# A change to a kernel

A Trainium2 kernel in raw Bass. Each change is traced through the code before it is run; then its result is given, and at the end why.

## The inputs

From the reference program:

~~~python
D_MODEL = 1024
BATCH = 1
SEQ = 1024
DEPTH = 2
DEC_BATCH = 8
DEC_SEQ = 4
PAST_LEN = 8192
PAGE_SIZE = 128
N_EVEN = (DEPTH + 1) // 2
N_ODD = DEPTH // 2
MLA_HEADS = 8
MLA_NOPE = 64
MLA_ROPE = 32
MLA_V = 64
MLA_Q_LORA = 384
MLA_KV_LORA = 256
MLA_WIDTH = MLA_HEADS * MLA_V
MLA_SCALE = (MLA_NOPE + MLA_ROPE) ** -0.5
ROPE_THETA = 10000.0
S5_GROUPS = 32
S5_GROUP_CH = 16
S5_STATE = 64
S5_WIDTH = S5_GROUPS * S5_GROUP_CH
NSA_HEADS = 16
NSA_KV_GROUPS = 2
NSA_REP = NSA_HEADS // NSA_KV_GROUPS
NSA_HEAD_DIM = 64
NSA_WIDTH = NSA_HEADS * NSA_HEAD_DIM
NSA_KV_WIDTH = NSA_KV_GROUPS * NSA_HEAD_DIM
NSA_BLOCK = 64
NSA_TOPK = 16
NSA_WINDOW = 512
NSA_QCHUNK = 64
NSA_SCALE = NSA_HEAD_DIM ** -0.5
FORCED_BONUS = float(NSA_REP + 1)
Q_BLOCK = 128
EPS = 1e-6
EVEN_SIZES = (MLA_Q_LORA, MLA_KV_LORA, MLA_ROPE, MLA_WIDTH, S5_WIDTH, S5_WIDTH)
EVEN_IN = sum(EVEN_SIZES)
ODD_SIZES = (NSA_WIDTH,) + (NSA_KV_WIDTH,) * 6 + (3 * NSA_HEADS, NSA_WIDTH)
ODD_IN = sum(ODD_SIZES)
~~~

The reference program's inputs, by name, type and shape:

~~~text
x_prompt: float32 [1, 1024, 1024]
x_sample: float32 [8, 4, 1024]
cache_mla: float32 [1, 640, 128, 288]
state_s5: float32 [1, 8, 32, 64, 2]
cache_nsa_kv: float32 [1, 640, 128, 4, 2, 64]
state_nsa_win: float32 [1, 8, 512, 2, 2, 64]
page_table: int32 [8, 64]
norm_even: float32 [1, 1024]
w_in_even: float32 [1, 1024, 2208]
mla_g_q: float32 [1, 384]
mla_g_kv: float32 [1, 256]
mla_w_uq: float32 [1, 384, 8, 96]
mla_w_uk: float32 [1, 256, 8, 64]
mla_w_uv: float32 [1, 256, 8, 64]
s5_lambda_re: float32 [1, 32, 64]
s5_lambda_im: float32 [1, 32, 64]
s5_log_dt: float32 [1, 32]
s5_b_re: float32 [1, 32, 64, 16]
s5_b_im: float32 [1, 32, 64, 16]
s5_c_re: float32 [1, 32, 16, 64]
s5_c_im: float32 [1, 32, 16, 64]
s5_d: float32 [1, 32, 16]
s5_w_glu: float32 [1, 512, 512]
s5_b_glu: float32 [1, 512]
w_out_even: float32 [1, 1024, 1024]
norm_odd: float32 [1, 1024]
w_in_odd: float32 [1, 1024, 2864]
nsa_pe_k: float32 [1, 64, 64]
nsa_pe_v: float32 [1, 64, 64]
nsa_phi1_k: float32 [1, 4096, 64]
nsa_phi2_k: float32 [1, 64, 64]
nsa_phi1_v: float32 [1, 4096, 64]
nsa_phi2_v: float32 [1, 64, 64]
w_out_odd: float32 [1, 1024, 1024]
norm_final: float32 [1024]
~~~

## The kernel

This version passes the check below. Parts that the changes do not touch are left out, as marked.

~~~python
from contextlib import ExitStack
import numpy as np
import concourse.bass as bass
import concourse.mybir as mybir
F32 = mybir.dt.float32
I32 = mybir.dt.int32
ALU = mybir.AluOpType
ACT = mybir.ActivationFunctionType
AX = mybir.AxisListType.X
ds = bass.ds
P = 128
D_MODEL, SEQ, DB, DT = 1024, 1024, 8, 4
NS = DB * DT
NTOK = SEQ + NS
# ... lines 15 to 21 left out
MH, NOPE, ROPE, MV = 8, 64, 32, 64
QL, KVL = 384, 256
ROW = KVL + ROPE
QD = NOPE + ROPE
MLA_SCALE = QD ** -0.5
LOW = QL + KVL + ROPE
# ... lines 28 to 33 left out
NH, NG, HD = 16, 2, 64
# ... lines 35 to 72 left out
        self.nc, self.c, self.S, self.x, self.h, self.hT, self.st, self.g = nc, c, S, x, h, hT, st, g
# ... lines 74 to 76 left out
        nc, S, st = self.nc, self.S, self.st
# ... lines 78 to 82 left out
        nc, S, st = self.nc, self.S, self.st
# ... lines 84 to 90 left out
        nc, S = self.nc, self.S
        pe.wait_ge(S["rs"], 2)
        for k in range(KD):
            t = nc.tensor.transpose(self.c["bank"][:, k // 4, (k % 4) * n:(k % 4 + 1) * n], self.h[:n, k * P:(k + 1) * P], self.c["ident"][:n, :n])
        t.then_inc(S["T"], 1)
    def turned(self, dve, n):
        nc, S = self.nc, self.S
        dve.wait_ge(S["T"], 1)
        for b in range(2):
            nc.vector.tensor_tensor(self.hT[:, 4 * b:4 * b + 4, :n], self.c["bank"][:, b, :4 * n].rearrange("p (k t) -> p k t", k=4),
                                    self.g[:, 4 * b:4 * b + 4].unsqueeze(2).broadcast_to((P, 4, n)), ALU.mult).then_inc(S["hT"], 1)
    def alone(self, n, src):
        nc, S = self.nc, self.S
# ... lines 104 to 118 left out
def even_projection(nc, a, d, c, act_t):
    zaT, zbT, cqT, ckvT, krT = (act_t[k] for k in ("zaT", "zbT", "cqT", "ckvT", "krT"))
    with ExitStack() as ctx:
# ... lines 122 to 135 left out
        trig = sb("ev_trig", [P, 2, ROPE // 2])
        rt = sb("ev_rt", [P, 4, ROPE // 2])
# ... lines 138 to 140 left out
        S = {n: cleared(nc, ctx, "ev_s_" + n) for n in names}
        bank = c["bank"]
# ... lines 143 to 154 left out
        def tile(n, tok0, prompt, i, following=None):
            with nc.Block() as block:
# ... lines 157 to 185 left out
                def _(pe):
# ... lines 187 to 204 left out
                    t = nc.tensor.transpose(bank[:QD, 2, 2 * n:3 * n], rows[:n, ROW - QD:ROW], c["ident"][:n, :n])
                    t.then_inc(S["T2"], 1)
                @block.vector
                def _(dve):
# ... lines 209 to 219 left out
                    hr = ROPE // 2
                    x1, x2 = low[:n, QL + KVL:QL + KVL + hr], low[:n, QL + KVL + hr:LOW]
                    nc.vector.tensor_tensor(rt[:n, 0], x1, trig[:n, 0], ALU.mult)
                    nc.vector.tensor_tensor(rt[:n, 1], x2, trig[:n, 1], ALU.mult)
                    nc.vector.tensor_tensor(rt[:n, 2], x1, trig[:n, 1], ALU.mult)
                    link(nc.vector.tensor_tensor(rt[:n, 3], x2, trig[:n, 0], ALU.mult))
                    nc.vector.tensor_tensor(rows[:n, KVL:KVL + hr], rt[:n, 0], rt[:n, 1], ALU.subtract)
                    link(nc.vector.tensor_tensor(rows[:n, KVL + hr:ROW], rt[:n, 2], rt[:n, 3], ALU.add))
# ... lines 228 to 243 left out
                    nc.vector.tensor_tensor(cqT[:, :, ds(tok0, n)], bank[:, 7, :3 * n].rearrange("p (k t) -> p k t", k=3),
                                            gq[:].unsqueeze(2).broadcast_to((P, 3, n)), ALU.mult)
                    nc.vector.tensor_copy(ckvT[:, :, ds(tok0, n)], bank[:, 2, :2 * n].rearrange("p (k t) -> p k t", k=2))
                    link(nc.vector.tensor_copy(krT[NOPE:QD, ds(tok0, n)], bank[NOPE:QD, 2, 2 * n:3 * n]))
# ... lines 248 to 254 left out
    bank = c["bank"]
# ... lines 256 to 292 left out
                for b in range(unit["nblk"]):
                    t = nc.tensor.matmul(o_ps(u)[lo:lo + HD], pT[:, u % 2, b * P + lo:b * P + lo + HD], unit["v"](b), start=b == 0, stop=b == unit["nblk"] - 1)
            t.then_inc(S["pv"], 1)
        buf["pe_before"](pe)
        scores(0)
        for u in range(n):
            if ("pe", u) in side:
                side["pe", u](pe)
            if u + 1 < n:
                scores(u + 1)
            values(u)
            if u >= 1:
                weighted(u - 1)
        weighted(n - 1)
    @block.scalar
    def _(act):
        for u in range(n):
            act.wait_ge(S["mx"], u + 1)
            if u >= 2:
                act.wait_ge(S["tr"], u - 1)
                act.wait_ge(S["rd"], u - 1)
            nc.scalar.activation(p[:, u % 2, :width(u)], scores_ps(u)[:, :width(u)], ACT.Exp, bias=nmax[:, u % 2:u % 2 + 1],
                                 accum_out=den[:, u % 2:u % 2 + 1]).then_inc(S["exp"], 1)
            if ("act", u) in side:
                side["act", u](act)
    @block.vector
    def _(dve):
        link = Chain(dve, S["dv"])
        def maximum(u):
            dve.wait_ge(S["sc"], u + 1)
            for lo, m in units[u]["masks"]:
                link(nc.vector.tensor_tensor(scores_ps(u)[:, lo:lo + P], scores_ps(u)[:, lo:lo + P], m, ALU.add))
            nc.vector.tensor_reduce(nmax[:, u % 2:u % 2 + 1], scores_ps(u)[:, :width(u)], AX, ALU.max, negate=True).then_inc(S["mx"], 1)
        def turned(u):
            dve.wait_ge(S["exp"], u + 1)
            if u >= 2:
                dve.wait_ge(S["o"], u - 1)
            nc.vector.reciprocal(rden[:, u % 2:u % 2 + 1], den[:, u % 2:u % 2 + 1]).then_inc(S["rd"], 1)
            dve.wait_ge(S["tr"], u + 1)
            if u >= 2:
                dve.wait_ge(S["pv"], u - 1)
            nc.vector.tensor_copy(pT[:, u % 2, :width(u)], pT_ps[:, :width(u)]).then_inc(S["pT"], 1)
        def out(u):
            dve.wait_ge(S["pv"], u + 1)
            dve.wait_ge(S["rd"], u + 1)
            units[u]["finish"](o_ps(u), rden[:, u % 2:u % 2 + 1], link).then_inc(S["o"], 1)
        buf["dve_before"](dve, link)
        maximum(0)
        for u in range(n):
            if ("dve", u) in side:
                side["dve", u](dve, link)
            if u + 1 < n:
                maximum(u + 1)
            turned(u)
            if u >= 1:
                out(u - 1)
        out(n - 1)
        dve.wait_ge(S["o"], n)
ATT_SEMS = ["qk", "sc", "mx", "exp", "tr", "rd", "pT", "pv", "o", "dv"]
def mla_prompt(nc, a, d, c, act_t):
    cqT, ckvT, krT, oa, qlat, qrope = (act_t[k] for k in ("cqT", "ckvT", "krT", "oa", "qlat", "qrope"))
    bank = c["bank"]
    with ExitStack() as ctx:
        ctx.callback(nc.all_engine_barrier)
        def sb(name, shape):
            return ctx.enter_context(nc.sbuf_tensor(name, shape, F32))
        cosT = sb("mp_cos", [P, NTOK])
        sinT = sb("mp_sin", [P, NTOK])
        rt = sb("mp_rt", [P, 2, 512])
        wq = sb("mp_wq", [P, 3, QD + ROPE])
        wk = sb("mp_wk", [P, 2, NOPE])
        wkT = sb("mp_wkT", [NOPE, 2, P])
        wv = sb("mp_wv", [P, 2, MV])
        qT = sb("mp_qT", [P, NTOK])
        v = sb("mp_v", [P, NTILE, MV])
        buf = {"p": sb("mp_p", [P, 2, SEQ]), "pT": sb("mp_pT", [P, 2, SEQ]), "nmax": sb("mp_nmax", [P, 2]),
               "den": sb("mp_den", [P, 2]), "rden": sb("mp_rden", [P, 2])}
        S = {n: cleared(nc, ctx, "mp_s_" + n) for n in ["tab", "w", "pre", "ev"] + ATT_SEMS}
        half = ROPE // 2
        with nc.Block() as block:
            @block.sync
            def _(sp):
                sp.dma_start(cosT[NOPE:QD], a["c_rope_cosT"]).then_inc(S["tab"], 16)
                sp.dma_start(sinT[NOPE:QD], a["c_rope_sinT"]).then_inc(S["tab"], 16)
                sp.wait_ge(S["tab"], 32)
        with nc.Fori(0, MH) as h:
            with nc.Block() as block:
                @block.sync
                def _(sp):
                    uq = a["mla_w_uq"][0].rearrange("(k p) h e -> p k h e", p=P)
                    sp.dma_start(wq[:, :, 0:QD], uq[:, :, ds(h, 1), :].rearrange("p k h e -> p k (h e)")).then_inc(S["w"], 16)
                    for lo, src in ((QD, NOPE + half), (QD + half, NOPE)):
                        sp.dma_start(wq[:, :, lo:lo + half], uq[:, :, ds(h, 1), src:src + half].rearrange("p k h e -> p k (h e)")).then_inc(S["w"], 16)
                    for dst, src in ((wk, a["mla_w_uk"]), (wv, a["mla_w_uv"])):
                        sp.dma_start(dst[:], src[0].rearrange("(k p) h e -> p k h e", p=P)[:, :, ds(h, 1), :].rearrange("p k h e -> p k (h e)")).then_inc(S["w"], 16)
                parts = ((0, 512), (512, 512), (SEQ, NS))
                def pe_before(pe):
                    pe.wait_ge(S["w"], 80)
                    for j, (t0, n) in enumerate(parts):
                        for k in range(3):
                            nc.tensor.matmul(bank[:QD, 2 * j, :n], wq[:, k, 0:QD], cqT[:, k, t0:t0 + n], start=k == 0, stop=k == 2)
                        for k in range(3):
                            t = nc.tensor.matmul(bank[NOPE:QD, 2 * j + 1, :n], wq[:, k, QD:QD + ROPE], cqT[:, k, t0:t0 + n], start=k == 0, stop=k == 2)
                        t.then_inc(S["pre"], 1)
                    for i in range(NTILE):
                        for k in range(2):
                            t = nc.tensor.matmul(bank[:, 6, i * MV:(i + 1) * MV], ckvT[:, k, i * P:(i + 1) * P], wv[:, k, :], start=k == 0, stop=k == 1)
                    for k in range(2):
                        t = nc.tensor.transpose(bank[:NOPE, 7, k * P:(k + 1) * P], wk[:, k, :], c["ident"][:])
                    t.then_inc(S["pre"], 1)
                    pe.wait_ge(S["ev"], 2)
                    for j in range(2):
                        for k in range(2):
                            t = nc.tensor.matmul(bank[:NOPE, 2 * j, :], wk[:, k, :], ckvT[:, k, j * 512:(j + 1) * 512], start=k == 0, stop=k == 1)
                        t.then_inc(S["pre"], 1)
                    pe.wait_ge(S["ev"], 5)
                    for k in range(2):
                        t = nc.tensor.matmul(bank[:, 4, k * NS:(k + 1) * NS], wkT[:, k, :], qT[:NOPE, SEQ:NTOK], start=True, stop=True)
                    t.then_inc(S["pre"], 1)
                def dve_before(dve, link):
                    for j, (t0, n) in enumerate(parts):
                        dve.wait_ge(S["pre"], j + 1)
                        nc.vector.tensor_scalar(qT[:NOPE, t0:t0 + n], bank[:NOPE, 2 * j, :n], MLA_SCALE, None, ALU.mult)
                        nc.vector.scalar_tensor_tensor(out=rt[NOPE:QD, 0, :n], in0=bank[NOPE:QD, 2 * j, :n], scalar=MLA_SCALE,
                                                       in1=cosT[NOPE:QD, t0:t0 + n], op0=ALU.mult, op1=ALU.mult)
                        link(nc.vector.scalar_tensor_tensor(out=rt[NOPE:QD, 1, :n], in0=bank[NOPE:QD, 2 * j + 1, :n], scalar=MLA_SCALE,
                                                            in1=sinT[NOPE:QD, t0:t0 + n], op0=ALU.mult, op1=ALU.mult))
                        nc.vector.tensor_tensor(qT[NOPE:QD, t0:t0 + n], rt[NOPE:QD, 0, :n], rt[NOPE:QD, 1, :n], ALU.add).then_inc(S["ev"], 1)
                        dve.wait_ge(S["ev"], j + 1)
                    dve.wait_ge(S["pre"], 4)
                    nc.vector.tensor_copy(v[:].rearrange("p i e -> p (i e)"), bank[:, 6, :]).then_inc(S["ev"], 1)
                    nc.vector.tensor_copy(wkT[:].rearrange("p k e -> p (k e)"), bank[:NOPE, 7, 0:2 * P]).then_inc(S["ev"], 1)
                    for j in range(2):
                        dve.wait_ge(S["pre"], 5 + j)
                        nc.vector.tensor_copy(krT[:NOPE, j * 512:(j + 1) * 512], bank[:NOPE, 2 * j, :]).then_inc(S["qk"], 1)
                    dve.wait_ge(S["pre"], 7)
                    link(nc.vector.tensor_copy(qlat[:, :, ds(h, 1), :].rearrange("p k h t -> p k (h t)"), bank[:, 4, 0:2 * NS].rearrange("p (k t) -> p k t", k=2)))
                    nc.vector.tensor_copy(qrope[NOPE:QD, ds(h, 1), :].rearrange("p h t -> p (h t)"), qT[NOPE:QD, SEQ:NTOK]).then_inc(S["qk"], 1)
                def finish(i):
                    def f(o, r, link):
                        return nc.vector.tensor_scalar(oa[:, i, ds(h * MV, MV)], o, r, None, ALU.mult)
                    return f
                units = [{"q0": i * P, "nblk": i + 1, "kT": krT[:QD, :], "v": (lambda b: v[:, b, :]),
                          "masks": [(i * P, c["causal"][:])], "finish": finish(i)} for i in range(NTILE)]
                buf.update(pe_before=pe_before, dve_before=dve_before, qk_ready=3)
                attention(nc, c, block, S, buf, units, qT, QD)
            next_iteration(nc, [s for n, s in S.items() if n != "tab"])
def mla_sample(nc, a, d, c, act_t):
    ckvT, krT, oa, qlat, qrope = (act_t[k] for k in ("ckvT", "krT", "oa", "qlat", "qrope"))
    bank = c["bank"]
    NQ = MH * DT
    GP = 4
    NG4 = NPAGE // GP
    with ExitStack() as ctx:
        ctx.callback(nc.all_engine_barrier)
        def sb(name, shape):
            return ctx.enter_context(nc.sbuf_tensor(name, shape, F32))
        pg = sb("ms_pg", [P, NPAGE, ROW])
        kT = sb("ms_kT", [P, 2, 2, GP * P])
        rT = sb("ms_rT", [P, 2, GP * P])
        s = sb("ms_s", [NQ, PAST])
        sn = sb("ms_sn", [NQ, DT])
        mask = sb("ms_mask", [NQ, DT])
        q = sb("ms_q", [P, 2, NQ])
        qr = sb("ms_qr", [P, NQ])
        knew = sb("ms_knew", [P, DT])
        new = sb("ms_new", [DT, ROW])
        gmax = sb("ms_gmax", [NQ, NG4 + 1])
        nmax = sb("ms_nmax", [NQ, 1])
        gden = sb("ms_gden", [NQ, NG4 + 1])
        den = sb("ms_den", [NQ, 2])
        pT = sb("ms_pT", [P, 2, 512])
        pnT = sb("ms_pnT", [DT, NQ])
        ol = sb("ms_ol", [NQ, KVL])
        olT = sb("ms_olT", [P, 2, MH, DB, DT])
        s_w = cleared(nc, ctx, "ms_s_w")
        s_page = cleared(nc, ctx, "ms_s_page")
        names = ["new", "q", "tr", "kT", "kR", "sc", "s", "mx", "exp", "pt", "pT", "pv", "ol", "olt", "dv", "done"]
        S = {n: cleared(nc, ctx, "ms_s_" + n) for n in names}
        s_group = [cleared(nc, ctx, f"ms_s_group{i}") for i in range(NG4)]
        def load_group(eng, b, gi):
            pages = [eng.value_load(c["pages"][0:1, ds(b * NPAGE + GP * gi + j, 1)], min_val=0, max_val=POOL - 1) for j in range(GP)]
            for j, page in enumerate(pages):
                eng.dma_start(pg[:, GP * gi + j, :], a["cache_mla"][0, ds(page, 1)].rearrange("a p r -> (a p) r")).then_inc(s_group[gi], 16)
        def load_rest(eng, b):
            for gi in range(NG4 // 2, NG4):
                load_group(eng, b, gi)
        def load_next(eng, b, queue):
            nxt = eng.snap((b + 1) % DB)
            for gi in range(queue, NG4 // 2, 2):
                eng.wait_ge(S["pv"], gi + 1)
                eng.sem_clear(s_group[gi])
                load_group(eng, nxt, gi)
        with nc.Block() as block:
            @block.sync
            def _(sp):
                sp.dma_start(mask[:], a["c_mla_new"]).then_inc(s_w, 16)
                sp.wait_ge(s_w, 16)
                for gi in range(0, NG4 // 2, 2):
                    load_group(sp, 0, gi)
            @block.scalar
            def _(act):
                for gi in range(1, NG4 // 2, 2):
                    load_group(act, 0, gi)
            @block.vector
            def _(dve):
                nc.vector.memset(qr[:NOPE], 0.0).then_inc(S["done"], 1)
                nc.vector.memset(knew[:NOPE], 0.0).then_inc(S["done"], 1)
                dve.wait_ge(S["done"], 2)
        with nc.Fori(0, DB) as b:
            with nc.Block() as block:
# ... lines 504 to 509 left out
                def _(act):
                    for gi in range(NG4):
# ... lines 512 to 514 left out
                        nc.scalar.activation(rT[:QD, gi % 2, :], bank[:QD, 3 * (gi % 2) + 2, :], ACT.Copy).then_inc(S["kR"], 1)
# ... lines 516 to 528 left out
                def _(pe):
                    def turn(gi):
# ... lines 531 to 534 left out
                        for j in range(GP):
                            for k in range(2):
                                nc.tensor.transpose(bank[:, 3 * (gi % 2) + k, j * P:(j + 1) * P], pg[:, GP * gi + j, k * P:(k + 1) * P], c["ident"][:])
                            t = nc.tensor.transpose(bank[:QD, 3 * (gi % 2) + 2, j * P:(j + 1) * P], pg[:, GP * gi + j, ROW - QD:ROW], c["ident"][:])
                        t.then_inc(S["tr"], 1)
                    def score(gi):
# ... lines 541 to 547 left out
                        nc.tensor.matmul(o, qr[:QD, :], rT[:QD, gi % 2, :], start=False, stop=True).then_inc(S["sc"], 1)
# ... lines 549 to 558 left out
                    nc.tensor.matmul(o, qr[:QD, :], knew[:QD, :], start=False, stop=True).then_inc(S["sc"], 1)
# ... lines 560 to 585 left out
                def _(dve):
# ... lines 587 to 589 left out
                    nc.vector.tensor_copy(knew[NOPE:QD, :], krT[NOPE:QD, ds(SEQ + b * DT, DT)])
                    nc.vector.tensor_copy(qr[NOPE:QD, :].rearrange("p (h t) -> p h t", t=DT), qrope[NOPE:QD, :, ds(b * DT, DT)]).then_inc(S["q"], 1)
# ... lines 592 to 646 left out
    bank = c["bank"]
# ... lines 648 to 821 left out
    bank = c["bank"]
# ... lines 823 to 839 left out
        S = {n: cleared(nc, ctx, "sp_s_" + n) for n in names}
# ... lines 841 to 926 left out
    bank = c["bank"]
# ... lines 928 to 942 left out
        S = {n: cleared(nc, ctx, "ss_s_" + n) for n in names}
# ... lines 944 to 1006 left out
    bank = c["bank"]
# ... lines 1008 to 1023 left out
        S = {n: cleared(nc, ctx, "eo_s_" + n) for n in names}
# ... lines 1025 to 1070 left out
        def iteration(after=None, now=None, before=None):
# ... lines 1072 to 1122 left out
        iteration(after=prompt(0))
        iteration(after=prompt(1), now=prompt(0))
        with nc.Fori(1, NTILE - 1) as i:
            iteration(after=(P, (i + 1) * P, i + 1), now=prompt(i), before=(P, (i - 1) * P, i - 1))
        iteration(after=sample, now=prompt(NTILE - 1), before=prompt(NTILE - 2))
        iteration(now=sample, before=prompt(NTILE - 1))
        iteration(before=sample)
def odd_projection(nc, a, d, c, o):
    kv, ksT, kwT, gate, kTs = (o[k] for k in ("kv", "ksT", "kwT", "gate", "kTs"))
    bank = c["bank"]
# ... lines 1133 to 1148 left out
        S = {n: cleared(nc, ctx, "op_s_" + n) for n in names}
# ... lines 1150 to 1252 left out
    bank = c["bank"]
# ... lines 1254 to 1268 left out
        S = {n: cleared(nc, ctx, "cm_s_" + n) for n in names}
# ... lines 1270 to 1399 left out
    bank = c["bank"]
# ... lines 1401 to 1417 left out
        S = {n: cleared(nc, ctx, "np_s_" + n) for n in ["q", "cs", "cx", "ce", "cp", "ct", "ctt", "cv"] + ATT_SEMS}
# ... lines 1419 to 1441 left out
                    def pe_before(pe):
                        pe.wait_ge(S["q"], 32)
                        for i in range(NTILE):
                            t = nc.tensor.matmul(bank[:, 7, i * NC:(i + 1) * NC], qT[:HQ, i * P:(i + 1) * P], kcp[:HQ, gg, :], start=True, stop=True)
                        t.then_inc(S["cs"], 1)
                    def dve_before(dve, link):
                        link(nc.vector.tensor_copy(gh[:], gate[:, 0:NTILE, :].rearrange("p i (b h) -> p b i h", b=3)[:, :, :, ds(h, 1)].rearrange("p b i h -> p b (i h)")))
                    def cmp_max(dve, link):
                        V = nc.vector
                        dve.wait_ge(S["cs"], 1)
                        link(V.tensor_tensor(sc[:], bank[:, 7, 0:NTILE * NC].rearrange("p (i n) -> p i n", i=NTILE), cmask[:], ALU.add))
                        link(V.tensor_reduce(cm[:, 0], sc[:], AX, ALU.max))
                        link(V.tensor_scalar(cm[:, 0], cm[:, 0], -1e20, None, ALU.max))
                        V.tensor_tensor(sc[:], sc[:], cm[:, 0].unsqueeze(2).broadcast_to((P, NTILE, NC)), ALU.subtract).then_inc(S["cx"], 1)
                    def cmp_exp(act):
                        act.wait_ge(S["cx"], 1)
                        nc.scalar.activation(sc[:], sc[:], ACT.Exp).then_inc(S["ce"], 1)
                    def cmp_norm(dve, link):
                        V = nc.vector
                        dve.wait_ge(S["ce"], 1)
                        link(V.tensor_reduce(cm[:, 1], sc[:], AX, ALU.add))
                        link(V.tensor_scalar(cm[:, 1], cm[:, 1], 1e-30, None, ALU.max))
                        link(V.reciprocal(cm[:, 2], cm[:, 1]))
                        link(V.tensor_tensor(cm[:, 2], cm[:, 2], gh[:, 0], ALU.mult))
                        V.tensor_tensor(sc[:], sc[:], cm[:, 2].unsqueeze(2).broadcast_to((P, NTILE, NC)), ALU.mult).then_inc(S["cp"], 1)
                    def cmp_turn(half):
                        def f(pe):
                            pe.wait_ge(S["cp"], 1)
                            if half:
                                pe.wait_ge(S["ctt"], 1)
                            for i in range(4):
                                t = nc.tensor.transpose(bank[:NC, 7, i * P:(i + 1) * P], sc[:, 4 * half + i, :], c["ident"][:])
                            t.then_inc(S["ct"], 1)
                        return f
                    def cmp_turned(half):
                        def f(dve, link):
                            dve.wait_ge(S["ct"], half + 1)
                            nc.vector.tensor_copy(pcT[:NC, half * 512:(half + 1) * 512], bank[:NC, 7, :]).then_inc(S["ctt"], 1)
                        return f
                    def cmp_values(pe):
                        pe.wait_ge(S["ctt"], 2)
                        for i in range(NTILE):
                            for lo in range(0, P, HD):
                                t = nc.tensor.matmul(bank[lo:lo + HD, 7, i * HD:(i + 1) * HD], pcT[:, i * P + lo:i * P + lo + HD], vcp[:, gg * HD:(gg + 1) * HD], start=True, stop=True)
                        t.then_inc(S["cv"], 1)
                    def cmp_add(dve, link):
                        dve.wait_ge(S["cv"], 1)
                        dve.wait_ge(S["o"], NTILE + 1)
                        dst = oall[:, :, ds(h * HD, HD)]
                        link(nc.vector.tensor_tensor(dst, bank[:, 7, :].rearrange("p (i x) -> p i x", i=NTILE), dst, ALU.add))
                    side = {("dve", 0): cmp_max, ("act", 0): cmp_exp, ("dve", 1): cmp_norm, ("pe", 2): cmp_turn(0), ("dve", 3): cmp_turned(0),
                            ("pe", 4): cmp_turn(1), ("dve", 5): cmp_turned(1), ("pe", 6): cmp_values, ("dve", NTILE + 2): cmp_add}
                    def finish(i, branch):
                        def f(o_ps, r, link):
                            link(nc.vector.tensor_tensor(coef[:, 0:1], r, gh[:, branch, i:i + 1], ALU.mult))
                            dst = oall[:, i, ds(h * HD, HD)]
                            if branch == 1:
                                return nc.vector.tensor_scalar(dst, o_ps, coef[:, 0:1], None, ALU.mult)
                            return nc.vector.scalar_tensor_tensor(out=dst, in0=o_ps, scalar=coef[:, 0:1], in1=dst, op0=ALU.mult, op1=ALU.add)
                        return f
                    units = []
                    for i in range(NTILE):
                        units.append({"q0": i * P, "nblk": i + 1, "kT": ksT[:HQ, gg, :], "masks": [(i * P, c["causal"][:])], "finish": finish(i, 1),
                                      "v": lambda b: kv[:, b, 3 * KVW + gg * HD:3 * KVW + (gg + 1) * HD]})
                    for i in range(NTILE):
                        b0 = max(0, i - WIN // P)
                        masks = [((i - b0) * P, c["causal"][:])] + ([(0, c["winlow"][:])] if i >= WIN // P else [])
                        units.append({"q0": i * P, "nblk": i - b0 + 1, "kT": kwT[:HQ, gg, b0 * P:], "masks": masks, "finish": finish(i, 2),
                                      "v": lambda b, b0=b0: kv[:, b0 + b, 5 * KVW + gg * HD:5 * KVW + (gg + 1) * HD]})
                    buf.update(pe_before=pe_before, dve_before=dve_before, qk_ready=0, side=side)
                    attention(nc, c, block, S, buf, units, qT, HQ)
                next_iteration(nc, S.values())
        with nc.Block() as block:
            @block.sync
            def _(sp):
                sp.wait_ge(s_win, 16)
def nsa_sample(nc, a, d, c, o):
    kTs, kcT, vc = (o[k] for k in ("kTs", "kcT", "vc"))
    bank = c["bank"]
    NQ = NH * DT
    GP = 4
    NG4 = NPAGE // GP
    AHEAD = 8
    ACT_GROUPS = 3
    SIDE = 6
    SEL = NBLK + 1
    with ExitStack() as ctx:
        ctx.callback(nc.all_engine_barrier)
        def sb(name, shape):
            return ctx.enter_context(nc.sbuf_tensor(name, shape, F32))
        qall = sb("ns_qall", [P, NR, NS])
        q = sb("ns_q", [P, NQ])
        pg = sb("ns_pg", [P, NPAGE, 2 * KVW])
        kT = sb("ns_kT", [P, 2, 512])
        s = sb("ns_s", [NQ, PAST])
        sn = sb("ns_sn", [NQ, 2, DT])
        pT = sb("ns_pT", [P, 2, 512])
        pnT = sb("ns_pnT", [DT, 2, NQ])
        vnew = sb("ns_vnew", [DT, 2, KVW])
        calibi = sb("ns_calibi", [NQ, NBLK])
        bonus = sb("ns_bonus", [NQ, SEL])
        balibi = sb("ns_balibi", [NQ, SEL])
        kalibi = sb("ns_kalibi", [NQ, BLK])
        nalibi = sb("ns_nalibi", [NQ, DT])
        walibi = sb("ns_walibi", [NQ, WIN])
        same = sb("ns_same", [NQ, NQ])
        pc = sb("ns_pc", [NQ, NBLK])
        pcT = sb("ns_pcT", [NPAGE, 2, NQ])
        vcb = sb("ns_vcb", [NPAGE, 2, KVW])
        score = sb("ns_score", [NQ, SEL])
        left = sb("ns_left", [NQ, 2, SEL])
        top = sb("ns_top", [NQ, 2, 8])
        selb = sb("ns_selb", [NQ, SEL])
        st = sb("ns_st", [NQ, 8])
        gmax = sb("ns_gmax", [NQ, NG4 + 1])
        gden = sb("ns_gden", [NQ, NG4 + 1])
        win = sb("ns_win", [P, WIN // P, 2 * KVW])
        sw = sb("ns_sw", [NQ, WIN])
        wden = sb("ns_wden", [NQ, 2])
        wmax = sb("ns_wmax", [NQ, 3])
        wT = sb("ns_wT", [P, WIN // P * NQ])
        kwin = sb("ns_kwin", [P, WIN])
        ob = sb("ns_ob", [NQ, 3, HD])
        s_w = cleared(nc, ctx, "ns_s_w")
        s_zero = cleared(nc, ctx, "ns_s_zero")
        names = ["q", "new", "cs", "cx", "ce", "pc", "pcT", "imp", "sel", "co", "tr", "kT", "sc", "s", "mx", "exp", "pt", "pT", "pv", "ob", "st", "dv",
                 "wt", "wk", "ws", "wx", "we", "wp", "wpT", "wo", "nk", "sb"]
        S = {n: cleared(nc, ctx, "ns_s_" + n) for n in names}
        s_group = [cleared(nc, ctx, f"ns_s_group{i}") for i in range(NG4)]
        def load_group(eng, b, gi, js=range(GP)):
            pages = [eng.value_load(c["pages"][0:1, ds(b * NPAGE + GP * gi + j, 1)], min_val=0, max_val=POOL - 1) for j in js]
            for j, page in zip(js, pages):
                eng.dma_start(pg[:, GP * gi + j, :], a["cache_nsa_kv"][0, ds(page, 1)].rearrange("a p k g d -> (a p) (k g d)")[:, 2 * KVW:4 * KVW]).then_inc(s_group[gi], 16)
        def load_rest(eng, b):
            for gi in range(AHEAD, NG4 - ACT_GROUPS):
                load_group(eng, b, gi)
        def load_next(eng, b, queue):
            nxt = eng.snap((b + 1) % DB)
            for gi in range(queue, AHEAD, 2):
                eng.wait_ge(S["pv"], gi + 1)
                eng.sem_clear(s_group[gi])
                load_group(eng, nxt, gi)
        with nc.Block() as block:
            @block.scalar
            def _(act):
                for dst, key in ((calibi, "c_calibi"), (bonus, "c_bonus"), (balibi, "c_balibi"), (kalibi, "c_kalibi"), (nalibi, "c_nalibi"),
                                 (walibi, "c_walibi"), (same, "c_same")):
                    act.dma_start(dst[:], a[key]).then_inc(s_w, 16)
                for gg in range(NG):
                    act.dma_start(qall[gg * HD:(gg + 1) * HD], d["qT"].rearrange("(g r x) t -> g x r t", g=NG, x=HD)[gg][:, :, SEQ:NTOK]).then_inc(s_w, 16)
                for gi in range(1, AHEAD, 2):
                    load_group(act, 0, gi)
                act.wait_ge(s_w, 16 * 9)
            @block.sync
            def _(sp):
                for gi in range(0, AHEAD, 2):
                    load_group(sp, 0, gi)
            @block.vector
            def _(dve):
                nc.vector.memset(q[:], 0.0).then_inc(s_zero, 1)
                dve.wait_ge(s_zero, 1)
        with nc.Fori(0, DB) as b:
            with nc.Block() as block:
                @block.sync
                def _(sp):
                    sp.dma_start(win[:], a["state_nsa_win"][0, ds(b, 1)].rearrange("b (i p) k g d -> p (b i) (k g d)", p=P)).then_inc(S["new"], 16)
                    sp.dma_start(vnew[:, 0, :], a["o_nsa_rows_sample"][0, ds(b, 1)].rearrange("b t k g d -> (b t) (k g d)")[:, 3 * KVW:4 * KVW]).then_inc(S["new"], 16)
                    sp.dma_start(vnew[:, 1, :], a["o_nsa_win_sample"][0, ds(b, 1), WIN - DT:WIN].rearrange("b t k g d -> (b t) (k g d)")[:, KVW:2 * KVW]).then_inc(S["new"], 16)
                    load_rest(sp, b)
                    load_next(sp, b, 0)
                @block.gpsimd
                def _(pool):
                    pool.wait_ge(S["sel"], 1)
                    for gi in range(NG4):
                        pool.wait_ge(S["s"], gi + 1)
                        cols = s[:, gi * 512:(gi + 1) * 512].rearrange("p (n k) -> p n k", k=BLK)
                        nc.gpsimd.tensor_tensor(cols, cols, selb[:, gi * 8:(gi + 1) * 8].unsqueeze(2).broadcast_to((NQ, 512 // BLK, BLK)), ALU.add).then_inc(S["sb"], 1)
                @block.scalar
                def _(act):
                    act.wait_ge(S["cx"], 1)
                    nc.scalar.activation(pc[:], pc[:], ACT.Exp, bias=st[:, 0:1], accum_out=st[:, 1:2]).then_inc(S["ce"], 1)
                    def keys(gi):
                        act.wait_ge(S["tr"], gi + 1)
                        if gi >= 2:
                            act.wait_ge(S["sc"], gi - 1)
                        nc.scalar.activation(kT[:, gi % 2, :], bank[:, gi % 2, :], ACT.Copy).then_inc(S["kT"], 1)
                    keys(0)
                    act.wait_ge(S["wx"], 1)
                    nc.scalar.activation(sw[:], sw[:], ACT.Exp, bias=wmax[:, 2:3], accum_out=wden[:, 0:1]).then_inc(S["we"], 1)
                    nc.scalar.activation(sn[:, 1], sn[:, 1], ACT.Exp, bias=wmax[:, 2:3], accum_out=wden[:, 1:2]).then_inc(S["we"], 1)
                    late = [(NG4 - ACT_GROUPS + n // GP, n % GP) for n in range(ACT_GROUPS * GP)]
                    for gi in range(1, NG4):
                        keys(gi)
                        if gi >= 2 and gi - 2 < len(late):
                            load_group(act, b, late[gi - 2][0], [late[gi - 2][1]])
                    act.wait_ge(S["mx"], NG4 + 2)
                    nc.scalar.activation(sn[:, 0], sn[:, 0], ACT.Exp, bias=st[:, 4:5], accum_out=gden[:, NG4:NG4 + 1]).then_inc(S["exp"], 1)
                    for gi in range(NG4):
                        cols = slice(gi * 512, (gi + 1) * 512)
                        nc.scalar.activation(s[:, cols], s[:, cols], ACT.Exp, bias=st[:, 4:5], accum_out=gden[:, gi:gi + 1]).then_inc(S["exp"], 1)
                    load_next(act, b, 1)
                    act.wait_ge(S["ob"], 6)
                    act.dma_start(d["os"][ds(b, 1)].rearrange("b m k x -> (b m) k x"), ob[:]).then_inc(S["st"], 16)
                    act.wait_ge(S["st"], 16)
                @block.tensor
                def _(pe):
                    ident = c["ident"]
                    pe.wait_ge(S["q"], 2)
                    nc.tensor.matmul(bank[:NQ, 4, 0:NBLK], q[:], kcT[:, ds(b, 1), :].rearrange("p b j -> p (b j)"), start=True, stop=True).then_inc(S["cs"], 1)
                    for j in range(2):
                        t = nc.tensor.matmul(bank[:NQ, 5, j * DT:(j + 1) * DT], q[:], kTs[:, j, ds(b * DT, DT)], start=True, stop=True)
                    t.then_inc(S["nk"], 1)
                    def turn(gi):
                        pe.wait_ge(s_group[gi], 16 * GP)
                        if gi >= 2:
                            pe.wait_ge(S["kT"], gi - 1)
                        for j in range(GP):
                            t = nc.tensor.transpose(bank[:, gi % 2, j * P:(j + 1) * P], pg[:, GP * gi + j, 0:KVW], ident[:])
                        t.then_inc(S["tr"], 1)
                    def score(gi):
                        pe.wait_ge(S["kT"], gi + 1)
                        if gi >= 2:
                            pe.wait_ge(S["s"], gi - 1)
                        nc.tensor.matmul(bank[:NQ, 2 + gi % 2, :], q[:], kT[:, gi % 2, :], start=True, stop=True).then_inc(S["sc"], 1)
                    turn(0)
                    pe.wait_ge(S["new"], 48)
                    for i in range(WIN // P):
                        t = nc.tensor.transpose(bank[:, 6, i * P:(i + 1) * P], win[:, i, 0:KVW], ident[:])
                    t.then_inc(S["wt"], 1)
                    pe.wait_ge(S["wk"], 1)
                    nc.tensor.matmul(bank[:NQ, 7, :], q[:], kwin[:], start=True, stop=True).then_inc(S["ws"], 1)
                    turn(1)
                    score(0)
                    pe.wait_ge(S["pc"], 1)
                    nc.tensor.matmul(bank[:NQ, 4, 0:NBLK], same[:], pc[:], start=True, stop=True).then_inc(S["imp"], 1)
                    for half in range(2):
                        t = nc.tensor.transpose(bank[:NPAGE, 6, half * NQ:(half + 1) * NQ], pc[:, half * NPAGE:(half + 1) * NPAGE], ident[:NQ, :NQ])
                    t.then_inc(S["imp"], 1)
                    for gi in range(1, NG4):
                        if gi + 1 < NG4:
                            turn(gi + 1)
                        score(gi)
                        if gi == SIDE:
                            pe.wait_ge(S["pcT"], 2)
                            for half in range(2):
                                t = nc.tensor.matmul(bank[:NQ, 4, 256:256 + KVW], pcT[:, half, :], vcb[:, half, :], start=half == 0, stop=half == 1)
                            t.then_inc(S["co"], 1)
                            pe.wait_ge(S["we"], 2)
                            for i in range(WIN // P):
                                nc.tensor.transpose(bank[:, 6, i * NQ:(i + 1) * NQ], sw[:, i * P:(i + 1) * P], ident[:NQ, :NQ])
                            nc.tensor.transpose(bank[:DT, 6, 256:256 + NQ], sn[:, 1], ident[:NQ, :NQ]).then_inc(S["wp"], 1)
                            pe.wait_ge(S["wpT"], 2)
                            for i in range(WIN // P):
                                nc.tensor.matmul(bank[:NQ, 7, 0:KVW], wT[:, i * NQ:(i + 1) * NQ], win[:, i, KVW:2 * KVW], start=i == 0, stop=False)
                            nc.tensor.matmul(bank[:NQ, 7, 0:KVW], pnT[:, 1, :], vnew[:, 1, :], start=False, stop=True).then_inc(S["wo"], 1)
                    def probs(gi):
                        pe.wait_ge(S["exp"], gi + 2)
                        if gi >= 2:
                            pe.wait_ge(S["pT"], gi - 1)
                        for j in range(GP):
                            t = nc.tensor.transpose(bank[:, gi % 2, j * NQ:(j + 1) * NQ], s[:, (GP * gi + j) * P:(GP * gi + j + 1) * P], ident[:NQ, :NQ])
                        t.then_inc(S["pt"], 1)
                    pe.wait_ge(S["exp"], 1)
                    nc.tensor.transpose(bank[:DT, 6, 0:NQ], sn[:, 0], ident[:NQ, :NQ]).then_inc(S["pt"], 1)
                    probs(0)
                    for gi in range(NG4):
                        if gi + 1 < NG4:
                            probs(gi + 1)
                        pe.wait_ge(S["pT"], gi + 2)
                        if gi == 0:
                            nc.tensor.matmul(bank[:NQ, 3, 0:KVW], pnT[:, 0, :], vnew[:, 0, :], start=True, stop=False)
                        for j in range(GP):
                            t = nc.tensor.matmul(bank[:NQ, 3, 0:KVW], pT[:, gi % 2, j * NQ:(j + 1) * NQ], pg[:, GP * gi + j, KVW:2 * KVW],
                                                 start=False, stop=gi == NG4 - 1 and j == GP - 1)
                        t.then_inc(S["pv"], 1)
                @block.vector
                def _(dve):
                    link = Chain(dve, S["dv"])
# ... lines 1720 to 1804 left out
    bank = c["bank"]
# ... lines 1806 to 1822 left out
        S = {n: cleared(nc, ctx, "oo_s_" + n) for n in names}
# ... lines 1824 to 1876 left out
        def iteration(after=None, now=None, before=None):
# ... lines 1878 to 1923 left out
        iteration(after=(P, 0, prompt_rows(0)))
        iteration(after=(P, P, prompt_rows(1)), now=(P, 0))
        with nc.Fori(1, NTILE - 1) as i:
            iteration(after=(P, (i + 1) * P, prompt_rows(i + 1)), now=(P, i * P), before=(P, prompt_out(i - 1)))
        iteration(after=(NS, SEQ, sample_rows), now=(P, (NTILE - 1) * P), before=(P, prompt_out(NTILE - 2)))
        iteration(now=(NS, SEQ), before=(P, prompt_out(NTILE - 1)))
        iteration(before=(NS, lambda sp: a["o_y_sample"].rearrange("b t d -> (b t) d")))
def build(nc, a):
# ... lines 1932 to 1941 left out
    with ExitStack() as ctx:
# ... lines 1943 to 1946 left out
             "bank": ctx.enter_context(nc.psum_tensor("bank", [P, 8, 512], F32))}
        load_constants(nc, a, c)
        with ExitStack() as even:
            def ev(name, shape):
                return even.enter_context(nc.sbuf_tensor(name, shape, F32))
            act_t = {"zaT": ev("zaT", [P, 4, NTOK]), "zbT": ev("zbT", [P, 4, NTOK]), "cqT": ev("cqT", [P, 3, NTOK]),
# ... lines 1953 to 1984 left out
def constants():
# ... lines 1986 to 1988 left out
    half = ROPE // 2
# ... lines 1990 to 1998 left out
    rt = np.tile(step, NH)[:, None]
# ... lines 2000 to 2003 left out
    return {
# ... lines 2005 to 2009 left out
        "c_rope_sinT": np.concatenate([-sin.T, sin.T]),
# ... lines 2011 to 2019 left out
        "c_nalibi": np.where(step[None] <= rt, rs * step[None], NEG).astype(f),
        "c_walibi": np.where(w >= rt, rs * (w - WIN), NEG).astype(f),
        "c_same": ((rg == rg.T) & (rt == rt.T)).astype(f),
# ... lines 2023 to 2045 left out
~~~

## The check

Each version is built for the chip and then run in the instruction-level simulator with its race detector on. The run must end, and the outputs must be finite and agree with the reference within bounds. A version can fail by a data race, a semaphore race, a deadlock, NaN or inf, wrong values, a read of memory that it has not written, or a refusal by the build. The simulator fills memory that was never written with NaN and refuses most reads of bytes that still belong to an earlier tile. The race detector takes semaphore waits and drains, with what follows from them, as order. Queue order serves between TensorE's matmuls and transposes, except in the row-tile case below; on another engine it does not order a compute instruction's write after an earlier compute instruction's read, whatever the distance. It also counts as data races, when nothing orders them, two engines on one PSUM bank and 32-partition quadrant, reads included; two matmuls from different row tiles of one tiling mode into one bank and quadrant; and two Pool instructions in which different Q7 cores both read or both write the same 16 partitions, the cores being counted from each operand's start partition. A wait on an engine's compute instruction covers its earlier compute instructions. Most reads of SBUF or PSUM bytes last written under another tensor's name are refused, padding included.

## Change 1, to the kernel above

~~~diff
--- before.py
+++ after.py
@@ -1522,7 +1522,7 @@
     GP = 4
     NG4 = NPAGE // GP
     AHEAD = 8
-    ACT_GROUPS = 3
+    ACT_GROUPS = 4
     SIDE = 6
     SEL = NBLK + 1
     with ExitStack() as ctx:
@@ -1632,8 +1632,8 @@
                     late = [(NG4 - ACT_GROUPS + n // GP, n % GP) for n in range(ACT_GROUPS * GP)]
                     for gi in range(1, NG4):
                         keys(gi)
-                        if gi >= 2 and gi - 2 < len(late):
-                            load_group(act, b, late[gi - 2][0], [late[gi - 2][1]])
+                        if gi >= 1 and gi - 1 < len(late):
+                            load_group(act, b, late[gi - 1][0], [late[gi - 1][1]])
                     act.wait_ge(S["mx"], NG4 + 2)
                     nc.scalar.activation(sn[:, 0], sn[:, 0], ACT.Exp, bias=st[:, 4:5], accum_out=gden[:, NG4:NG4 + 1]).then_inc(S["exp"], 1)
                     for gi in range(NG4):
~~~

### Trace

1. The diff, hunk by hunk.
- Hunk 1: `ACT_GROUPS` goes from 3 to 4. It sets the end of the range in `load_rest` (SP queue) and the contents of `late` (ACT queue). It touches `pg` and `s_group`.
- Hunk 2: the guard and index of the ACT page loads move from `gi - 2` to `gi - 1`. It touches the `value_load` of `c["pages"]`, the DMAs into `pg[:, GP * gi + j, :]` and the increments of `s_group`.

2. Constants. `NPAGE` is defined in lines left out. The reference gives `PAST_LEN` 8192 and `PAGE_SIZE` 128, so 64 pages. The printed code agrees: `s` is `[NQ, PAST]`, and it is sliced as `gi * 512:(gi + 1) * 512` for `gi in range(NG4)`, so `NG4` = 8192 / 512 = 16. With `GP` = 4, `NPAGE` = 64. Shapes are unchanged, so no space sum is needed.

3. Who loads which group before the change. Groups 0 to 7 come from the prologue or from `load_next`. `load_rest` covers `range(8, 13)`. `late` has 12 entries, groups 13 to 15. The ACT loop runs `gi` = 1 to 15 and loads for `gi` = 2 to 13, indices 0 to 11. All 12 entries are issued, so each group receives 4 × 16 = 64. That matches `pe.wait_ge(s_group[gi], 16 * GP)`.

4. Who loads which group after the change. `load_rest` covers `range(8, 12)`, groups 8 to 11. `late = [(12 + n // 4, n % 4) for n in range(16)]` has 16 entries. The loop is still `for gi in range(1, NG4)`, which is 15 trips. By hand:
- `gi` = 1: index 0, (12, 0).
- `gi` = 4: index 3, (12, 3); group 12 is complete.
- `gi` = 8: index 7, (13, 3).
- `gi` = 12: index 11, (14, 3).
- `gi` = 13, 14, 15: indices 12, 13, 14, that is (15, 0), (15, 1), (15, 2).
Is index 15, (15, 3), issued anywhere? It would need `gi` = 16, outside the range. `keys(0)` stands before the loop and has no load beside it. `load_next(act, b, 1)` covers `range(1, 8, 2)` only. Page 63 is never loaded, and `s_group[15]` can reach at most 48.

5. A second cycle, met earlier. `keys(gi)` opens with `act.wait_ge(S["tr"], gi + 1)`, which needs `turn(gi)` on TensorE. `turn(gi)` opens with `pe.wait_ge(s_group[gi], 64)`. The load at trip `gi` comes after `keys(gi)` in the ACT stream, so it is issued only after `turn(gi)` has completed. Trip 15: `keys(15)` waits for `tr` ≥ 16, which needs `turn(15)`, which needs `s_group[15]` ≥ 64. At that point only (15, 0) and (15, 1) are issued, from trips 13 and 14, so the semaphore stops at 32, which corrects the 48 of step 4. ACT stands at the wait in `keys(15)`. TensorE stands at the wait in `turn(15)`, reached at PE trip `gi` = 14. This holds on every schedule, on batch `b` = 0.

6. Do the earlier groups stall? Group 12 is fully issued after `keys(4)` and is needed by `turn(12)`. Group 13 is issued after `keys(8)` and is needed by `turn(13)`. Group 14 is issued after `keys(12)` and is needed by `turn(14)`; `keys(12)` needs only `turn(12)` and `sc` ≥ 11, which PE supplies at trips 10 and 11. All three groups complete, so the run gets as far as `turn(15)`.

7. Can stale counts let the wait pass? `s_group` is made by `cleared(...)` before the loop, and no printed line increments `s_group[15]` before the ACT loads of `b` = 0. The wait cannot be met by other increments, so page 63 of `pg` is never read unwritten: the transposes sit behind the wait. How groups 8 to 15 are cleared between batches is in lines left out, and the second batch is never reached.

8. Does anything race before the hang? On `b` = 0, the ACT loads write pages 48 to 61, which nothing has read yet. SP writes pages 32 to 47, which are disjoint from them. Each group's semaphore is waited only at its full count of 64. The Trainium skill, DMA: Bandwidth & Descriptors, states that only the full increment means the data has landed, and 64 is the full sum of four DMAs. Group 12 now has one issuing queue, ACT, and its reader `turn(12)` waits for 64. The operands have the same form as before: a DRAM source, an SBUF destination and no cast, issued from ACT.

9. Weighing. One fault is certain on every schedule: TensorE waits for `s_group[15]` ≥ 64, the count stays at 32, and ACT waits for `tr` ≥ 16 before issuing more. Even past that cycle the fourth page has no DMA. No race, unwritten read or build refusal comes first. The forecast is a deadlock in the first batch of `nsa_sample`.

Verdict before the run: it deadlocks (chance of passing: 2 in 100).

### Result

The version deadlocked.

~~~text
DeadlockException: Deadlock detected!
simulate(): machine quiescent with 17 timeline(s) still parked — deadlock:
  core 0 I-12726: parked on SemWait { wait: SyncWait { sync_type: semaphore, id: 125, ant_name: Some("ns_s_pv"), wait_mode: sem_ge_imm, wait_value: Some(1), wait_reg: None }, receive_overhead_ns: 0 }
  core 0 I-13121: parked on SemWait { wait: SyncWait { sync_type: semaphore, id: 130, ant_name: Some("ns_s_s"), wait_mode: sem_ge_imm, wait_value: Some(15), wait_reg: None }, receive_overhead_ns: 35 }
  core 0 I-13485: parked on SemWait { wait: SyncWait { sync_type: semaphore, id: 133, ant_name: Some("ns_s_tr"), wait_mode: sem_ge_imm, wait_value: Some(16), wait_reg: None }, receive_overhead_ns: 4 }
  core 0 I-14079: parked on SemWait { wait: SyncWait { sync_type: semaphore, id: 144, ant_name: Some("ns_s_group15"), wait_mode: sem_ge_imm, wait_value: Some(64), wait_reg: None }, receive_overhead_ns: 12 }
  core 0 I-14400: parked on SemWait { wait: SyncWait { sync_type: semaphore, id: 131, ant_name: Some("ns_s_sc"), wait_mode: sem_ge_imm, wait_value: Some(15), wait_reg: None }, receive_overhead_ns: 7 }
[cut]
~~~

## Trying a fix

Steps 4 and 5 found it: `ns_s_group15` at 64 is the wait of `turn(15)`, `ns_s_tr` at 16 that of `keys(15)`. A repair must issue all 16 entries of `late` by trip 14; two per trip finish at trip 8 and keep `ACT_GROUPS = 4`.

~~~diff
--- before.py
+++ after.py
@@ -1633,6 +1633,6 @@
                     for gi in range(1, NG4):
                         keys(gi)
-                        if gi >= 1 and gi - 1 < len(late):
-                            load_group(act, b, late[gi - 1][0], [late[gi - 1][1]])
+                        for group, j in late[2 * gi - 2:2 * gi]:
+                            load_group(act, b, group, [j])
                     act.wait_ge(S["mx"], NG4 + 2)
                     nc.scalar.activation(sn[:, 0], sn[:, 0], ACT.Exp, bias=st[:, 4:5], accum_out=gden[:, NG4:NG4 + 1]).then_inc(S["exp"], 1)
~~~

Trips 1 to 8 take the slices 0:2 to 14:16, so groups 12 to 15 are issued in full after `keys(2)`, `keys(4)`, `keys(6)` and `keys(8)`, before their waits, and each counts 64. The first loads still follow `tr` ≥ 2 of this batch. ACT makes 32 page loads per batch including `load_next`, under the 36 that SP made before. The clearing of the groups between batches rests on left-out lines, a small risk. Chance of passing: 92 in 100.

The patched version passed the check.

By the code, two loads per trip send out all 16 entries by trip 8. The run confirms that the wait of `turn(15)` is then met and that the later batches finish too; the patched version was not run on a chip. It cures the fault and keeps `ACT_GROUPS = 4` and the start at trip 1. It gives up the spacing of one load per trip. "by trip 14" is too strict: loads placed before `keys(15)` within trip 15 would also serve.

## Why change 1 failed

The rule comes from the code: all four loads of group g must be issued on ACT before `keys(g)`, for every group that ACT loads. Before the change, `ACT_GROUPS = 3` gave 12 entries, and with `gi - 2` the last, (15, 3), went at trip 13, ahead of `keys(15)`. A chip would hang too, since the code never supplies the count of 64.

The trace in hindsight. Step 5 decided it, with both waits found in the message. The count of 32 recomputes, though the message does not print it. Step 2 inferred `NPAGE` = 64 without its defining line; the parked waits agree with `NG4` = 16. Step 6 rested on left-out VectorE lines to carry TensorE past the `gi == SIDE` waits; the parked wait on group 15 settles that. Step 7 left the clearing of groups 8 to 15 open, and the deadlocked run did not reach it. The patched version ran through all batches with group 12 on ACT, so the left-out clearing serves there.

To carry over. When a change moves more page loads into an engine's loop or shifts their index, count the entries against the trips. Then check that the last load of each group is issued before that engine's own wait on the consumer of the group.
